# A change to a kernel

A Trainium2 kernel in Tile. Each change is traced through the code before it is run; then its result is given, and at the end why.

## The inputs

From the reference program:

~~~python
D_MODEL = 1024
BATCH = 1
SEQ = 512
DEPTH = 1
HEAD_DIM = 64
RMS_EPS = 1e-6
NEG_INF = -1e30
ATTN_SCALE = HEAD_DIM ** -0.5
POOL_WIDTH = 512
POOL_GROUPS = 4
POOL_GROUP_DIM = POOL_WIDTH // POOL_GROUPS
POOL_WINDOWS = (2, 4, 8, 16)
SWA_Q_HEADS = 8
SWA_KV_HEADS = 2
SWA_GROUP = SWA_Q_HEADS // SWA_KV_HEADS
SWA_WINDOW = 128
SWA_BLOCK = 128
SWA_WIDTH = SWA_Q_HEADS * HEAD_DIM
SWA_KV_WIDTH = SWA_KV_HEADS * HEAD_DIM
MOBA_HEADS = 8
MOBA_BLOCK = 256
MOBA_TOPK = 3
MOBA_Q_CHUNK = 64
MOBA_WIDTH = MOBA_HEADS * HEAD_DIM
N_BRANCH = 3
IN_SIZES = (POOL_WIDTH, POOL_WIDTH,
            SWA_WIDTH, SWA_KV_WIDTH, SWA_KV_WIDTH, SWA_WIDTH,
            MOBA_WIDTH, MOBA_WIDTH, MOBA_WIDTH, MOBA_WIDTH,
            N_BRANCH * D_MODEL)
IN_WIDTH = sum(IN_SIZES)
kernel_name = "hybrid_pool_swa_moba_gated_merge"
_drawn_inputs = setup_inputs
def setup_inputs(seed: int = 0) -> dict:
    key = jax.random.key(seed)
    ks = jax.random.split(key, 11)
    nrm = jax.random.normal
    x = nrm(ks[0], (BATCH, SEQ, D_MODEL), jnp.float32)
    norm_g = 1.0 + 0.05 * nrm(ks[1], (DEPTH, D_MODEL), jnp.float32)
    w_in = nrm(ks[2], (DEPTH, D_MODEL, IN_WIDTH), jnp.float32) * D_MODEL ** -0.5
    pool_w = nrm(ks[3], (DEPTH, POOL_GROUPS, POOL_GROUP_DIM, POOL_GROUP_DIM), jnp.float32) * POOL_GROUP_DIM ** -0.5
    pool_scale = 1.0 + 0.1 * nrm(ks[4], (DEPTH, POOL_WIDTH), jnp.float32)
    sink_logits = 0.5 * nrm(ks[5], (DEPTH, SWA_Q_HEADS), jnp.float32)
    w_proj_a = nrm(ks[6], (DEPTH, POOL_WIDTH, D_MODEL), jnp.float32) * POOL_WIDTH ** -0.5
    w_proj_b = nrm(ks[7], (DEPTH, SWA_WIDTH, D_MODEL), jnp.float32) * SWA_WIDTH ** -0.5
    w_proj_c = nrm(ks[8], (DEPTH, MOBA_WIDTH, D_MODEL), jnp.float32) * MOBA_WIDTH ** -0.5
    w_out = nrm(ks[9], (DEPTH, D_MODEL, D_MODEL), jnp.float32) * D_MODEL ** -0.5
    final_norm_g = 1.0 + 0.05 * nrm(ks[10], (D_MODEL,), jnp.float32)
    return {"x": x, "norm_g": norm_g, "w_in": w_in, "pool_w": pool_w, "pool_scale": pool_scale,
            "sink_logits": sink_logits, "w_proj_a": w_proj_a, "w_proj_b": w_proj_b,
            "w_proj_c": w_proj_c, "w_out": w_out, "final_norm_g": final_norm_g}
def setup_inputs(seed=0):
    import zlib
    import numpy as np
    out = dict(_drawn_inputs(seed))
    spreads = {}
    factors = {'sink_logits': 26.121}
    for name, (base, spread) in spreads.items():
        noise = np.random.default_rng([zlib.crc32(name.encode()), seed]).standard_normal(out[name].shape)
        drawn = base * np.exp(spread * noise) if base else spread * noise
        out[name] = __import__('jax').numpy.asarray(drawn.astype(out[name].dtype))
    for name, factor in factors.items():
        out[name] = (out[name] * factor).astype(out[name].dtype)
    return out
~~~

## The kernel

This version passes the check below.

~~~python
from contextlib import ExitStack
import concourse.bass as bass
import concourse.tile as tile
from concourse import mybir
from concourse._compat import with_exitstack
from concourse.masks import make_identity
F32 = mybir.dt.float32
F32R = mybir.dt.float32r
I32 = mybir.dt.int32
AF = mybir.ActivationFunctionType
OP = mybir.AluOpType
P = 128
D = 1024
S = 512
KT = D // P
NT = S // P
HD = 64
NEG = -1e30
BIG = 3e38
EPS = 1e-6
SCALE = HD ** -0.5
WINDOWS = (2, 4, 8, 16)
WIDTHS = (("ax", 512), ("az", 512), ("bq", 512), ("bk", 128), ("bv", 128), ("bz", 512),
          ("cq", 512), ("ck", 512), ("cv", 512), ("cz", 512), ("ga", D), ("gb", D), ("gc", D))
UNITS = ([("cq", i) for i in range(4)] + [("ck", 0), ("ck", 1)] + [("cv", i) for i in range(4)]
         + [("ck", 2), ("ck", 3), ("bk", 0), ("bv", 0)]
         + [(n, i) for n in ("bq", "ax", "az", "bz", "cz") for i in range(4)])
EARLY = 10
START, STEP = 57, 12
SCORE, NORM = (0, 1, 6, 6), 10
TURN_C, TURN_B = (15, 17, 21), (18, 21)
WEIGH = (27, 29)
VTURN, MIX = 12, 22
TAIL = 3
def weight_blocks():
    blocks = [(u, 1024) for u in UNITS]
    late = []
    for j in range(KT):
        blocks.append((("ga", j), 1024))
        if late:
            blocks.append((("wo", late.pop()), 1024))
        blocks += [(("gb", j), 1024), (("gc", j), 1024), (("pab", j), 1024), (("pc", j), 512)]
        if j < KT - TAIL:
            late.append(j)
    blocks += [(("wo", j), 1024) for j in range(KT - TAIL, KT)]
    return blocks
@with_exitstack
def trunk(ctx: ExitStack, tc: tile.TileContext, a, out: bass.AP):
    nc = tc.nc
    pool = ctx.enter_context(tc.tile_pool(name="sb", bufs=1))
    psum = ctx.enter_context(tc.tile_pool(name="ps", bufs=2, space=bass.MemoryType.PSUM))
    def const(name, shape, dt=F32):
        return pool.tile(shape, dt, name=name, tag=name, bufs=1)
    def t2(dt, name):
        return pool.tile([P, S], dt, name=name, tag="t2", bufs=35)
    def bank(tag, name):
        return psum.tile([P, 512], F32, name=name, tag=tag, bufs=2)
    blocks = weight_blocks()
    index = {name: n for n, (name, _) in enumerate(blocks)}
    raw_w, w_hi, w_lo = {}, {}, {}
    done = {"load": 0, "split": 0}
    def raw_tile(n):
        raw_w[n] = pool.tile([P, 1024], F32, name=f"wr{n}", tag="wr", bufs=4)
        return raw_w[n]
    def load_upto(n):
        while done["load"] <= min(n, len(blocks) - 1):
            m = done["load"]
            cols = blocks[m][1]
            nc.sync.dma_start(raw_tile(m)[:, :cols], a["w"][m][:, :cols])
            done["load"] += 1
    def parts_of(n):
        w_hi[n] = pool.tile([P, 1024], F32R, name=f"wh{n}", tag="wh", bufs=3)
        w_lo[n] = pool.tile([P, 1024], F32R, name=f"wl{n}", tag="wl", bufs=3)
    def split_cols(n, c):
        nc.scalar.copy(w_hi[n][:, c], raw_w[n][:, c])
        (nc.gpsimd if 4 <= n < 8 else nc.vector).tensor_sub(w_lo[n][:, c], raw_w[n][:, c], w_hi[n][:, c].bitcast(F32))
    def split_upto(n):
        while done["split"] <= min(n, len(blocks) - 1):
            m = done["split"]
            parts_of(m)
            split_cols(m, slice(0, blocks[m][1]))
            done["split"] += 1
            load_upto(m + 4)
    def weights(name, ahead=2):
        n = index[name]
        split_upto(n + ahead)
        return w_hi[n], w_lo[n]
    def split(src, name):
        hi, lo = t2(F32R, name + "h"), t2(F32R, name + "l")
        nc.scalar.copy(hi, src)
        nc.vector.tensor_sub(lo, src, hi.bitcast(F32))
        return hi, lo
    def mm3(ps, lh, ll, rh, rl, start, stop):
        nc.tensor.matmul(ps, lh, rh, start=start, stop=False)
        nc.tensor.matmul(ps, lh, rl, start=False, stop=False)
        nc.tensor.matmul(ps, ll, rh, start=False, stop=stop)
    opening = ctx.enter_context(ExitStack())
    opening.enter_context(tc.manual_schedule())
    one = const("one", [P, 1])
    nc.vector.memset(one, 1.0)
    nc.scalar.sqrt(one, one)
    zero = const("zero", [P, P])
    nc.vector.memset(zero, 0.0)
    warm = bank("T", "ps_warm")
    for n in range(2):
        nc.tensor.matmul(warm, zero, zero[:, 0:1].to_broadcast([P, 512]), start=True, stop=True)
    g_sb = const("g_sb", [P, KT])
    nc.scalar.dma_start(g_sb, a["norm_g"])
    xT = [t2(F32, f"xT{k}") for k in range(KT)]
    for n in range(2):
        raw_tile(n)
    for k in range(KT):
        nc.sync.dma_start(xT[k], a["xT"][:, k, :])
        if k % 2 == 0:
            c = slice(k * P, (k + 2) * P)
            for n in range(2):
                nc.sync.dma_start(raw_w[n][:, c], a["w"][n][:, c])
    done["load"] = 2
    load_upto(3)
    xn = pool.tile([P, NT, D], F32, name="xn", tag="v", bufs=1, padded_shape=[P, 5, 1024])
    for t in range(NT):
        nc.sync.dma_start(xn[:, t, :], a["x"][t * P:(t + 1) * P, :])
    sink_sb = const("sink_sb", [P, 8])
    nc.gpsimd.dma_start(sink_sb, bass.AP(tensor=a["sink"].tensor, offset=a["sink"].offset, ap=[[0, P], [1, 8]]))
    psc_sb = const("psc_sb", [P, 4])
    nc.gpsimd.dma_start(psc_sb, a["pool_scale"])
    ident = const("ident", [P, P])
    make_identity(nc, ident)
    mask_c = const("mask_c", [P, 512])
    nc.gpsimd.memset(mask_c, 0.0)
    nc.gpsimd.affine_select(out=mask_c[:, 384:], in_=mask_c[:, 384:], compare_op=OP.is_ge, fill=NEG,
                            base=0, pattern=[[-1, P]], channel_multiplier=1)
    mask_s = const("mask_s", [P, 256])
    nc.gpsimd.memset(mask_s, 0.0)
    nc.gpsimd.affine_select(out=mask_s[:, :P], in_=mask_s[:, :P], compare_op=OP.is_gt, fill=NEG,
                            base=0, pattern=[[1, P]], channel_multiplier=-1)
    nc.gpsimd.affine_select(out=mask_s[:, P:], in_=mask_s[:, P:], compare_op=OP.is_ge, fill=NEG,
                            base=0, pattern=[[-1, P]], channel_multiplier=1)
    count = const("count", [P, 16], I32)
    nc.gpsimd.iota(count, pattern=[[1, 16]], base=1, channel_multiplier=0)
    inv_count = const("inv_count", [P, 16])
    nsink = const("nsink", [P, 8])
    xg = []
    for n in range(2):
        parts_of(n)
    first = [bank("big", f"acc{n}") for n in range(2)]
    for k in range(KT):
        hi, lo = t2(F32R, f"xgh{k}"), t2(F32R, f"xgl{k}")
        nc.scalar.activation(hi, xT[k], AF.Copy, scale=g_sb[:, k:k + 1])
        nc.vector.scalar_tensor_tensor(lo, xT[k], g_sb[:, k:k + 1], hi.bitcast(F32),
                                       op0=OP.mult, op1=OP.subtract)
        xg.append((hi, lo))
        if k % 2 == 0:
            for n in range(2):
                split_cols(n, slice(k * P, (k + 2) * P))
        for n in range(2):
            c = slice(k * P, (k + 1) * P)
            mm3(first[n], w_hi[n][:, c], w_lo[n][:, c], hi, lo, k == 0, k == KT - 1)
    nc.vector.tensor_copy(inv_count, count)
    nc.vector.reciprocal(inv_count, inv_count)
    nc.vector.tensor_scalar_mul(nsink, sink_sb, -1.0)
    done["split"] = 2
    small = const("small", [P, 32])
    rstd = const("rstd", [P, NT])
    nscale = const("nscale", [P, NT])
    rstd_bc = const("rstd_bc", [P, S])
    hT = []
    def square(t):
        junk = pool.tile([P, 1280], F32, name=f"junk{t}", tag="p", bufs=2)
        nc.scalar.activation(junk[:, :D], xn[:, t, :], AF.Square, accum_out=small[:, t:t + 1])
    def norm_rows():
        nc.vector.tensor_scalar(small[:, 4:8], small[:, 0:4], 0.25 / D, 0.25 * EPS, op0=OP.mult, op1=OP.add)
        v, y, z = small[:, 4:8], small[:, 8:12], small[:, 12:16]
        nc.scalar.sqrt(y, v)
        nc.vector.reciprocal(z, y)
        nc.vector.tensor_mul(z, z, v)
        nc.vector.tensor_add(z, z, y)
        nc.vector.reciprocal(rstd, z)
        nc.vector.tensor_scalar_mul(nscale, rstd, -SCALE)
    def norm_bcast():
        ps = bank("T", "ps_bc")
        for t in range(NT):
            nc.tensor.transpose(ps[:, t * P:(t + 1) * P], rstd[:, t:t + 1].to_broadcast([P, P]), ident)
        nc.scalar.copy(rstd_bc, ps)
    def normed(k):
        tmp = t2(F32, f"ht{k}")
        nc.vector.scalar_tensor_tensor(tmp, xT[k], g_sb[:, k:k + 1], rstd_bc, op0=OP.mult, op1=OP.mult)
        hi, lo = const(f"hh{k}", [P, S], F32R), const(f"hl{k}", [P, S], F32R)
        nc.scalar.copy(hi, tmp)
        hT.append((hi, lo, tmp))
    def normed_rest(k):
        hi, lo, tmp = hT[k]
        nc.vector.tensor_sub(lo, tmp, hi.bitcast(F32))
        hT[k] = hi, lo
    parts, full = {}, {}
    pw = []
    vt = []
    def evacuate(u, ps):
        kind, i = u
        if kind == "ck" and UNITS.index(u) < EARLY:
            scaled = t2(F32, f"{kind}{i}s")
            nc.vector.tensor_mul(scaled, ps, rstd_bc)
            ps = scaled
        if kind in ("cq", "ck", "bq", "bk"):
            hi, lo = split(ps, f"{kind}{i}")
            two = pool.tile([P, 2, S], F32R, name=f"{kind}{i}two", tag="two", bufs=7)
            top, low = slice(0, HD), slice(HD, P)
            if kind[1] == "q":
                moves = ((top, 0, hi, top), (low, 0, lo, top), (low, 1, hi, low), (top, 1, lo, low))
                parts[u] = two
            else:
                moves = ((top, 0, hi, top), (low, 0, hi, top), (low, 1, hi, low), (top, 1, hi, low))
                parts[u] = two, lo
            for to, side, src, of in moves:
                nc.sync.dma_start(two[to, side, :].bitcast(F32), src[of, :].bitcast(F32))
        elif kind == "cz":
            full[u] = t2(F32, f"{kind}{i}")
            with tc.issue_after(exps[-1].ins):
                if i == 0:
                    for z in [(n, m) for n in ("az", "bz") for m in range(4)]:
                        nc.scalar.activation(full[z], full[z], AF.Silu)
                nc.scalar.activation(full[u], ps, AF.Silu)
        else:
            full[u] = t2(F32, f"{kind}{i}")
            nc.scalar.copy(full[u], ps)
            if kind == "ax":
                pool_windows(i)
    def value_tile():
        if not vt:
            vt.append(pool.tile([P, NT, 10, 2, HD], F32R, name="vt", tag="v", bufs=1))
        return vt[0]
    def keep_v(t, ps):
        p3 = ps.rearrange("p (h d) -> p h d", h=8)
        hi, lo = value_tile()[:, t, :8, 0, :], value_tile()[:, t, :8, 1, :]
        nc.scalar.activation(hi, p3, AF.Copy, scale=rstd[:, t:t + 1])
        nc.vector.scalar_tensor_tensor(lo, p3, rstd[:, t:t + 1], hi.bitcast(F32), op0=OP.mult, op1=OP.subtract)
    def turn_v(u):
        src = full.pop(u)
        ps = bank("T", "ps_v8")
        for t in range(NT):
            nc.tensor.transpose(ps[:, t * P:(t + 1) * P], src[:, t * P:(t + 1) * P], ident)
        p4 = ps.rearrange("p (t h d) -> p t h d", t=NT, h=2)
        for n in range(2):
            hi, lo = value_tile()[:, :, 8 + n, 0, :], value_tile()[:, :, 8 + n, 1, :]
            nc.scalar.copy(hi, p4[:, :, n, :])
            nc.vector.tensor_sub(lo, p4[:, :, n, :], hi.bitcast(F32))
    def pool_windows(i):
        w = WINDOWS[i]
        x = full.pop(("ax", i))
        cur, n = x, 1
        while n < w:
            nxt = t2(F32, f"xs{i}_{n}")
            nc.gpsimd.tensor_copy(nxt[:, :n], cur[:, :n])
            nc.vector.tensor_add(nxt[:, n:], cur[:, n:], cur[:, :S - n])
            cur, n = nxt, 2 * n
        pooled = t2(F32, f"pooled{i}")
        nc.vector.scalar_tensor_tensor(pooled, cur, 1.0 / w, x, op0=OP.mult, op1=OP.subtract)
        e = w - 1
        nc.vector.tensor_mul(pooled[:, :e], cur[:, :e], inv_count[:, :e])
        nc.vector.tensor_sub(pooled[:, :e], pooled[:, :e], x[:, :e])
        parts["pooled", i] = split(pooled, f"po{i}")
    def pool_mix(i):
        if not pw:
            pw_raw = t2(F32, "pw_raw")
            nc.gpsimd.dma_start(pw_raw, a["pool_w"])
            pw.extend(split(pw_raw, "pw"))
        ps = bank("PV", f"ps_mix{i}")
        c = slice(i * P, (i + 1) * P)
        mm3(ps, pw[0][:, c], pw[1][:, c], *parts["pooled", i], True, True)
        full["oa", i] = t2(F32, f"oa{i}")
        nc.scalar.activation(full["oa", i], ps, AF.Copy, scale=psc_sb[:, i:i + 1])
    heads, exps = {}, []
    class Head:
        pass
    def head(s):
        if s not in heads:
            h = heads[s] = Head()
            h.moba = s < 8
            n = s if h.moba else s - 8
            h.block, h.par = divmod(n, 2)
            h.rows = slice(h.par * HD, (h.par + 1) * HD)
            h.sink = h.block + 4 * h.par
            h.v = n if h.moba else 8 + h.par
            h.q = parts["cq" if h.moba else "bq", h.block]
            h.k = parts[("ck", h.block) if h.moba else ("bk", 0)]
            h.p = pool.tile([P, 1280], F32, name=f"p{s}", tag="p", bufs=2)
            h.st = pool.tile([P, 16], F32, name=f"st{s}", tag="st", bufs=4)
            h.pt, h.o = {}, None
        return heads[s]
    def place(h, i):
        if h.moba:
            return 64 * i * (i + 1), (i + 1) * P, 0
        return 256 * i, P if i == 0 else 256, max(0, i - 1) * P
    def score(s, i):
        h = head(s)
        at, n, k0 = place(h, i)
        wide = max(n, 192)
        ps = bank("S", f"ps_s{s}_{i}")
        qc, kc = slice(i * P, (i + 1) * P), slice(k0, k0 + wide)
        nc.tensor.matmul(ps[:, :wide], h.q[:, h.par, qc], h.k[0][:, h.par, kc], start=True, stop=False)
        nc.tensor.matmul(ps[:, :wide], h.q[h.rows, h.par, qc], h.k[1][h.rows, kc], start=False, stop=True)
        dst = h.p[:, at:at + n]
        if h.moba:
            mask, scale, least = mask_c[:, 512 - n:], nscale[:, i:i + 1], BIG
        else:
            mask, scale, least = mask_s[:, 256 - n:], -SCALE, nsink[:, h.sink:h.sink + 1]
        nc.vector.tensor_tensor_reduce(out=dst, in0=ps[:, :n], in1=mask, scale=scale, scalar=least,
                                       op0=OP.add, op1=OP.min, accum_out=h.st[:, i:i + 1])
        exps.append(nc.scalar.activation(dst, dst, AF.Exp, bias=h.st[:, i:i + 1], scale=-1.0,
                                         accum_out=h.st[:, 4 + i:5 + i]))
        if i == NT - 1 and not h.moba:
            exps[-1] = nc.scalar.activation(h.st[:, 8:12], h.st[:, 0:4], AF.Exp, bias=sink_sb[:, h.sink:h.sink + 1])
    def normalise(s):
        h = head(s)
        if not h.moba:
            nc.vector.tensor_add(h.st[:, 4:8], h.st[:, 4:8], h.st[:, 8:12])
        nc.vector.reciprocal(h.st[:, 12:16], h.st[:, 4:8])
        for i in range(NT):
            at, n, _ = place(h, i)
            dst = h.p[:, at:at + n]
            nc.vector.tensor_scalar_mul(dst, dst, h.st[:, 12 + i:13 + i])
    def turn(s, b):
        h = head(s)
        if h.moba:
            cells = ([(0, i) for i in range(4)], [(1, i) for i in range(1, 4)],
                     [(2, 2), (2, 3), None, (3, 3)])[b]
        else:
            cells = ([(0, 0), (0, 1), (2, 2), (2, 3)], [(1, 1), (1, 2), None, (3, 3)])[b]
        ps = bank("T", f"ps_t{s}_{b}")
        x, gap = 0, None
        for cell in cells:
            if cell is None:
                gap = x
                x += 64
                continue
            j, i = cell
            at, n, k0 = place(h, i)
            off = at + j * P - k0
            nc.tensor.transpose(ps[:, x:x + P], h.p[:, off:off + P], ident)
            x += P
        hi, lo = t2(F32R, f"pth{s}_{b}"), t2(F32R, f"ptl{s}_{b}")
        if gap is None:
            spans = [slice(0, x)]
        else:
            spans = [slice(0, gap), slice(gap + 64, x)]
            for t in (hi, lo):
                nc.gpsimd.memset(t[:, gap:gap + 64].bitcast(F32), 0.0)
        for c in spans:
            nc.scalar.copy(hi[:, c], ps[:, c])
            nc.vector.tensor_sub(lo[:, c], ps[:, c], hi[:, c].bitcast(F32))
        h.pt[b] = hi, lo
    def weigh(s, half):
        h = head(s)
        if h.moba:
            steps = [(0, 0, 0, 512, 0), (1, 1, 0, 384, 128), (2, 2, 0, 256, 256), (2, 3, 256, 192, 320)]
        else:
            steps = [(0, 0, 0, 256, 0), (0, 2, 256, 256, 256), (1, 1, 0, 256, 128), (1, 3, 256, 192, 320)]
        if h.o is None:
            h.o = bank("PV", f"ps_o{s}")
        for n in (0, 1) if half == 0 else (2, 3):
            b, j, x, w, q0 = steps[n]
            v = vt[0][:, j, h.v, :, :]
            for e in range(2):
                nc.tensor.matmul(h.o[:, q0:q0 + w], v, h.pt[b][e][:, x:x + w],
                                 start=n == 0 and e == 0, stop=n == 3 and e == 1)
        if half == 1:
            kind = "oc" if h.moba else "ob"
            if h.par == 0:
                full[kind, h.block] = t2(F32, f"{kind}{h.block}")
            rest = t2(F32, f"rest{s}")
            nc.scalar.copy(rest[:HD, :], h.o[HD:, :])
            nc.vector.tensor_add(full[kind, h.block][h.rows, :], h.o[:HD, :], rest[:HD, :])
    todo = {}
    def at(chunk, f, *args):
        todo.setdefault(chunk, []).append((f, args))
    chunk_of = {u: KT * n for n, u in enumerate(UNITS)}
    for n, c in ((2, 15), (3, 16), (4, 22), (5, 28), (6, 34), (7, 40), (8, 49), (9, 57), (10, 65), (11, 73)):
        at(c, split_upto, n)
    for n, c in ((0, 17), (1, 18)):
        at(c, evacuate, UNITS[n], first[n])
    for t, c in enumerate((19, 21, 23, 25)):
        at(c, square, t)
    at(27, norm_rows)
    at(32, norm_bcast)
    for k in range(KT):
        at(32 + 3 + 5 * k, normed, k)
        at(32 + 5 + 5 * k, normed_rest, k)
    for u in UNITS:
        if u[0] == "bv":
            at(chunk_of[u] + VTURN, turn_v, u)
        if u[0] == "ax":
            at(chunk_of[u] + MIX, pool_mix, u[1])
    for s in range(16):
        c = START + STEP * s
        for i, d in enumerate(SCORE):
            at(c + d, score, s, i)
        at(c + NORM, normalise, s)
        for b, d in enumerate(TURN_C if s < 8 else TURN_B):
            at(c + d, turn, s, b)
        for half, d in enumerate(WEIGH):
            at(c + d, weigh, s, half)
    chunk = 15
    def tick():
        nonlocal chunk
        for f, args in todo.pop(chunk, ()):
            f(*args)
        chunk += 1
    tick()
    for n, u in enumerate(UNITS[2:], 2):
        if n == 6:
            opening.close()
        src = xg if n < EARLY else hT
        wh, wl = weights(u, 0 if n < EARLY else 2)
        if u[0] == "cv":
            if u[1] == 0:
                vb = [bank(("big", "PV")[t // 2], f"acc_v{t}") for t in range(NT)]
            for m in range(8):
                k, t = 2 * u[1] + m // 4, m % 4
                tc_, c = slice(t * P, (t + 1) * P), slice(m // 4 * 512, (m // 4 + 1) * 512)
                mm3(vb[t], src[k][0][:, tc_], src[k][1][:, tc_], wh[:, c], wl[:, c], k == 0, k == KT - 1)
                if k == KT - 1:
                    keep_v(t, vb[t])
                tick()
            continue
        ps = bank("big" if n >= 6 else "PV" if n < 4 else "S", f"acc_{u[0]}{u[1]}")
        for k in range(KT):
            c = slice(k * P, (k + 1) * P)
            mm3(ps, wh[:, c], wl[:, c], src[k][0], src[k][1], k == 0, k == KT - 1)
            if k == KT - 1:
                evacuate(u, ps)
            tick()
    assert not todo, sorted(todo)
    acc = pool.tile([P, NT, D], F32, name="acc", tag="v", bufs=1, padded_shape=[P, 5, 1024])
    for t in range(NT):
        nc.gpsimd.dma_start(acc[:, t, :], a["x"][t * P:(t + 1) * P, :])
    fg_sb = [t2(F32, f"fg{n}") for n in range(2)]
    for n in range(2):
        nc.gpsimd.dma_start(fg_sb[n], bass.AP(tensor=a["fg"].tensor, offset=a["fg"].offset + n * 512,
                                              ap=[[0, P], [1, 512]]))
    y = {}
    def gated(n, i):
        o, z = full["o" + n, i], full[n + "z", i]
        nc.vector.tensor_mul(o, o, z)
        y[n, i] = split(o, f"y{n}{i}")
    def gate(n, j, sig, m):
        wh, wl = weights(("g" + n, j))
        ps = bank("big", f"ps_g{n}{j}")
        for k in range(KT):
            c = slice(k * P, (k + 1) * P)
            mm3(ps, wh[:, c], wl[:, c], *hT[k], k == 0, k == KT - 1)
        sig.append(t2(F32, f"sig{n}{j}"))
        last_sig = nc.scalar.activation(sig[m], ps, AF.Sigmoid)
        if (n, j) == ("c", KT - 1):
            with tc.issue_after(last_sig.ins):
                nc.scalar.sqrt(one, one)
    merged = {}
    def project(j, sig):
        m = t2(F32, f"m{j}")
        for b, n in enumerate("abc"):
            if b < 2:
                wh, wl = weights(("pab", j))
                at0 = b * 512
            else:
                wh, wl = weights(("pc", j))
                at0 = 0
            ps = bank("T", f"ps_p{n}{j}")
            for i in range(4):
                c = slice(at0 + i * P, at0 + (i + 1) * P)
                mm3(ps, wh[:, c], wl[:, c], *y[n, i], i == 0, i == 3)
            sg = sig[b]
            if b == 0:
                nc.vector.tensor_mul(m, ps, sg)
            else:
                t = t2(F32, f"t{n}{j}")
                nc.vector.tensor_mul(t, ps, sg)
                nc.vector.tensor_add(m, m, t)
        merged[j] = split(m, f"mg{j}")
    turns = [0]
    def out_bank(name):
        turns[0] += 1
        return bank(("S", "PV")[turns[0] % 2], name)
    def project_out(j):
        wh, wl = weights(("wo", j))
        for t in range(NT):
            for hf in range(2):
                ps = out_bank(f"ps_y{j}_{t}{hf}")
                tc_, c = slice(t * P, (t + 1) * P), slice(hf * 512, (hf + 1) * 512)
                mm3(ps, merged[j][0][:, tc_], merged[j][1][:, tc_], wh[:, c], wl[:, c], True, True)
                nc.vector.tensor_add(acc[:, t, c], acc[:, t, c], ps)
    for j in range(KT):
        sig = []
        gate("a", j, sig, 0)
        if j == 0:
            for i in range(4):
                gated("a", i)
        if 0 < j <= KT - TAIL:
            project_out(j - 1)
        gate("b", j, sig, 1)
        if j == 0:
            for i in range(4):
                gated("b", i)
        gate("c", j, sig, 2)
        if j == 0:
            for i in range(4):
                gated("c", i)
        project(j, sig)
    last = range(KT - TAIL, KT)
    wo = [weights(("wo", j)) for j in last]
    accs = {}
    ss = const("ss", [P, 48])
    prod = {}
    def tail_mm(t, hf, js, lo=0, hi=512):
        tc_, c = slice(t * P, (t + 1) * P), slice(hf * 512 + lo, hf * 512 + hi)
        if (t, hf, lo) not in accs:
            accs[t, hf, lo] = bank({0: "S", 1: "PV", 2: "T", 3: "big"}[t] if lo == 0 else "S", f"ps_z{t}{hf}{lo}")
        for j in js:
            mm3(accs[t, hf, lo][:, :hi - lo], merged[j][0][:, tc_], merged[j][1][:, tc_],
                wo[j - last[0]][0][:, c], wo[j - last[0]][1][:, c], j == last[0], j == last[-1])
    def col(t, n):
        return ss[:, 12 * t + n:12 * t + n + 1]
    def tail_sum(t, hf, part, lo=0, hi=512):
        c = slice(hf * 512 + lo, hf * 512 + hi)
        add = nc.vector.tensor_add(acc[:, t, c], acc[:, t, c], accs[t, hf, lo][:, :hi - lo])
        junk = pool.tile([P, 1280], F32, name=f"sq{t}{part}", tag="p", bufs=2)
        nc.scalar.activation(junk[:, lo:hi], acc[:, t, c], AF.Square, accum_out=col(t, part))
        v = nc.vector.tensor_scalar(col(t, 3 + part), col(t, part), 0.25 / D, 0.25 * EPS if part == 0 else
                                    col(t, 2 + part), op0=OP.mult, op1=OP.add)
        return add, v
    def tail_mul(t, hf, eng, lo=0, hi=512):
        if lo == 0:
            prod[t, hf] = t2(F32, f"yo{t}{hf}")
        eng.tensor_mul(prod[t, hf][:, lo:hi], acc[:, t, hf * 512 + lo:hf * 512 + hi], fg_sb[hf][:, lo:hi])
    def tail_factor(t, part):
        v, y, z, r = col(t, 3 + part), col(t, 6), col(t, 7), col(t, 8)
        nc.scalar.sqrt(y, v)
        nc.vector.reciprocal(z, y)
        nc.vector.scalar_tensor_tensor(z, z, v, y, op0=OP.mult, op1=OP.add)
        nc.vector.reciprocal(r, z)
    def tail_store(t):
        rows = slice(t * P, (t + 1) * P)
        nc.vector.tensor_scalar_mul(prod[t, 1], prod[t, 1], col(t, 8))
        nc.scalar.activation(prod[t, 0], prod[t, 0], AF.Copy, scale=col(t, 8))
        for hf in (1, 0):
            nc.sync.dma_start(out[rows, hf * 512:(hf + 1) * 512], prod[t, hf])
    for t, hf in ((0, 0), (0, 1), (1, 0), (1, 1)):
        tail_mm(t, hf, last[:-1])
    for t, hf in ((0, 0), (0, 1), (1, 0), (1, 1)):
        tail_mm(t, hf, last[-1:])
        tail_sum(t, hf, hf)
        tail_mul(t, hf, nc.vector if t == 1 else nc.gpsimd)
    tail_mm(2, 0, last)
    tail_sum(2, 0, 0)
    tail_mul(2, 0, nc.gpsimd)
    tail_factor(0, 1)
    tail_factor(1, 1)
    tail_store(0)
    tail_mm(2, 1, last)
    tail_sum(2, 1, 1)
    tail_mul(2, 1, nc.gpsimd)
    tail_store(1)
    tail_factor(2, 1)
    tail_mm(3, 0, last)
    tail_sum(3, 0, 0)
    tail_mm(3, 1, last, 0, 256)
    tail_sum(3, 1, 1, 0, 256)
    tail_mm(3, 1, last, 256, 512)
    add, v = tail_sum(3, 1, 2, 256, 512)
    tail_store(2)
    tail_mul(3, 0, nc.gpsimd)
    with tc.issue_after(add.ins):
        tail_mul(3, 1, nc.vector, 0, 256)
    with tc.issue_after(v.ins):
        tail_mul(3, 1, nc.vector, 256, 512)
    tail_factor(3, 2)
    tail_store(3)
def _layout(x, norm_g, w_in, pool_w, pool_scale, sink_logits, w_proj_a, w_proj_b, w_proj_c, w_out,
            final_norm_g):
    import numpy as np
    f = lambda v: np.asarray(v)
    x, w_in, w_out = f(x)[0], f(w_in)[0], f(w_out)[0]
    cols, o = {}, 0
    for n, width in WIDTHS:
        cols[n] = w_in[:, o:o + width]
        o += width
    def pairs(v, axis):
        s = list(v.shape)
        s[axis:axis + 1] = [2, 4, HD]
        return np.swapaxes(v.reshape(s), axis, axis + 1).reshape(v.shape)
    cols["bq"], cols["bz"] = pairs(cols["bq"], 1), pairs(cols["bz"], 1)
    proj = {"a": f(w_proj_a)[0], "b": pairs(f(w_proj_b)[0], 0), "c": f(w_proj_c)[0]}
    def block(w, j):
        k = w.shape[0] // P
        return w[:, j * P:(j + 1) * P].reshape(k, P, P).transpose(1, 0, 2).reshape(P, k * P)
    blocks = weight_blocks()
    w = np.zeros((len(blocks), P, 1024), x.dtype)
    for n, ((kind, j), width) in enumerate(blocks):
        if kind == "pab":
            w[n, :, :512], w[n, :, 512:] = block(proj["a"], j), block(proj["b"], j)
        elif kind == "pc":
            w[n, :, :512] = block(proj["c"], j)
        elif kind == "wo":
            w[n] = w_out[j * P:(j + 1) * P, :]
        elif kind == "cv":
            w[n] = cols[kind][2 * j * P:2 * (j + 1) * P].reshape(2, P, 512).transpose(1, 0, 2).reshape(P, 1024)
        else:
            w[n] = block(cols[kind], j)
    return {
        "x": x,
        "xT": x.T.reshape(KT, P, S).transpose(1, 0, 2),
        "norm_g": f(norm_g)[0].reshape(KT, P).T,
        "w": w,
        "pool_w": f(pool_w)[0].transpose(1, 0, 2).reshape(P, 512),
        "pool_scale": f(pool_scale)[0].reshape(4, P).T,
        "sink": f(sink_logits)[0],
        "fg": f(final_norm_g),
    }
def kernel(**inputs):
    import numpy as _np
    import concourse.bacc as _bacc
    import concourse.tile as _tile
    from concourse import mybir as _mybir
    from concourse.bass_utils import run_bass_kernel_spmd as _run
    nc = _bacc.Bacc("TRN2", target_bir_lowering=False, num_devices=1)
    arrays, args = {}, {}
    for name, v in _layout(**inputs).items():
        v = _np.ascontiguousarray(v)
        arrays[f"in_{name}"] = v
        args[name] = nc.dram_tensor(f"in_{name}", v.shape, _mybir.dt.from_np(v.dtype), kind="ExternalInput").ap()
    out = nc.dram_tensor("out_0", (S, D), _mybir.dt.float32, kind="ExternalOutput").ap()
    with _tile.TileContext(nc) as tc:
        trunk(tc, args, out)
    r = _run(nc, [arrays], core_ids=[0])
    return r.results[0]["out_0"].reshape(1, S, D)
~~~

## The check

Each version is built for the chip and then run in the instruction-level simulator with its race detector on. The run must end, and the outputs must be finite and agree with the reference within bounds. A version can fail by a data race, a semaphore race, a deadlock, NaN or inf, wrong values, a read of memory that it has not written, or a refusal by the build. The simulator fills memory that was never written with NaN and refuses most reads of bytes that still belong to an earlier tile. Tile gives a tile its slot at its first write; tiles of one tag take their slots in the order in which the code first writes them, while other ready work may be reordered; a deadlock over slots is found when the kernel is built. The race detector takes semaphore waits and drains, with what follows from them, as order. Queue order serves between TensorE's matmuls and transposes, except in the row-tile case below; on another engine it does not order a compute instruction's write after an earlier compute instruction's read, whatever the distance. It also counts as data races, when nothing orders them, two engines on one PSUM bank and 32-partition quadrant, reads included; two matmuls from different row tiles of one tiling mode into one bank and quadrant; and two Pool instructions in which different Q7 cores both read or both write the same 16 partitions, the cores being counted from each operand's start partition. A wait on an engine's compute instruction covers its earlier compute instructions. Most reads of SBUF or PSUM bytes last written under another tensor's name are refused, padding included.

## Change 1, to the kernel above

~~~diff
--- before.py
+++ after.py
@@ -52,7 +52,7 @@
     def const(name, shape, dt=F32):
         return pool.tile(shape, dt, name=name, tag=name, bufs=1)
     def t2(dt, name):
-        return pool.tile([P, S], dt, name=name, tag="t2", bufs=35)
+        return pool.tile([P, S], dt, name=name, tag="t2", bufs=31)
     def bank(tag, name):
         return psum.tile([P, 512], F32, name=name, tag=tag, bufs=2)
     blocks = weight_blocks()
@@ -203,15 +203,18 @@
             ps = scaled
         if kind in ("cq", "ck", "bq", "bk"):
             hi, lo = split(ps, f"{kind}{i}")
-            two = pool.tile([P, 2, S], F32R, name=f"{kind}{i}two", tag="two", bufs=7)
+            def pair(part):
+                return pool.tile([P, 2, S], F32R, name=f"{kind}{i}{part}", tag="two", bufs=9)
             top, low = slice(0, HD), slice(HD, P)
             if kind[1] == "q":
-                moves = ((top, 0, hi, top), (low, 0, lo, top), (low, 1, hi, low), (top, 1, lo, low))
-                parts[u] = two
+                two = parts[u] = pair("two")
+                moves = ((two, top, 0, hi, top), (two, low, 0, lo, top),
+                         (two, low, 1, hi, low), (two, top, 1, lo, low))
             else:
-                moves = ((top, 0, hi, top), (low, 0, hi, top), (low, 1, hi, low), (top, 1, hi, low))
-                parts[u] = two, lo
-            for to, side, src, of in moves:
+                his, los = parts[u] = pair("his"), pair("los")
+                moves = [(two, to, side, src, of) for two, src in ((his, hi), (los, lo))
+                         for to, side, of in ((top, 0, top), (low, 0, top), (low, 1, low), (top, 1, low))]
+            for two, to, side, src, of in moves:
                 nc.sync.dma_start(two[to, side, :].bitcast(F32), src[of, :].bitcast(F32))
         elif kind == "cz":
             full[u] = t2(F32, f"{kind}{i}")
@@ -298,7 +301,7 @@
         ps = bank("S", f"ps_s{s}_{i}")
         qc, kc = slice(i * P, (i + 1) * P), slice(k0, k0 + wide)
         nc.tensor.matmul(ps[:, :wide], h.q[:, h.par, qc], h.k[0][:, h.par, kc], start=True, stop=False)
-        nc.tensor.matmul(ps[:, :wide], h.q[h.rows, h.par, qc], h.k[1][h.rows, kc], start=False, stop=True)
+        nc.tensor.matmul(ps[:, :wide], h.q[:, h.par, qc], h.k[1][:, h.par, kc], start=False, stop=True)
         dst = h.p[:, at:at + n]
         if h.moba:
             mask, scale, least = mask_c[:, 512 - n:], nscale[:, i:i + 1], BIG
~~~

### Trace

**Step 1. The hunks.**
- Hunk 1: the `t2` tag falls from `bufs=35` to `bufs=31`. Each slot is 512 × 4 = 2048 bytes per partition.
- Hunk 2: tag `two` rises from 7 to 9 slots of 4096 bytes. Each q unit still takes one `two` tile. Each k unit now takes two, `his` and `los`, filled by eight sync DMAs instead of four, and `lo` of a k unit is no longer kept in `parts`.
- Hunk 3: the second score matmul takes all 128 rows of q and of `h.k[1][:, h.par, kc]`.

**Step 2. Space.** `t2` shrinks by 4 × 2048 = 8192 bytes and `two` grows by 2 × 4096 = 8192. The SBUF total is unchanged.

**Step 3. Do the new operands give the right product?** For par 0, side 0 of q holds qhi(top) on the top rows and qlo(top) on the low rows. `his` side 0 holds khi(top) on both halves, and `los` side 0 holds klo(top) on both.
- The first matmul sums qhi·khi + qlo·khi. The second now sums qhi·klo + qlo·klo. The old one gave qhi·klo, so the added term is tiny and belongs to the exact product.
- For par 1, q side 1 has hi(low) on the low rows and lo(low) on the top rows. `los` side 1 has lo(low) on both halves, so the pairing holds.
- All eight destinations, (two tiles) × (top, low) × (sides 0, 1), are written before a score reads them. The `for two, ...` inside the comprehension has its own scope, and the later loop rebinds `two` only after `parts[u]` is stored.
- Both matmuls now span 128 rows, so no change of row tile occurs inside the accumulation group.

Values close as correct.

**Step 4. Do 9 `two` slots suffice for 18 tiles?** Unit n is evacuated at chunk 8n+7 from n=2 on; cq0 and cq1 come at 17 and 18.
- cq0..cq3, ck0 (2), ck1 (2): 8 tiles by chunk 47.
- ck2 (n=10, chunk 87) brings the count to 10. Heads 0 and 1 score at 57..63 and 69..75, which frees cq0 and both ck0 tiles: 9 + 3 = 12 allowed.
- ck3 (chunk 95) brings 12, which just fits.
- bk (chunk 103) brings 14. Heads 2 and 3 end at chunk 99 and free three more: 15 allowed.
- bq0 (chunk 119) is the 15th. bq1 (chunk 127) is the 16th, after heads 4 and 5 end at 123: 18 allowed. bq2 and bq3 make 17 and 18.

In each case the releasing reads stand earlier in the code, so the tag cannot block itself.

**Step 5. Do 31 `t2` slots suffice in the opening and in the heads?**
- Opening: xT 8 + xg 16 = 24. Adding `scaled`, hi, lo and one `ht` gives at most 28, with xT shrinking from chunk 35 on.
- Chunk 264: oa, oc, ob, az, bz at 4 each = 20, cz0..cz2 = 3, head 15's turned tiles = 4, `rest` = 1. That is 28.
- After chunk 271: 24 tiles in `full`.

Both places fit in 31.

**Step 6. And in the merge loop?** `fg_sb` takes 2 tiles, read only by `tail_mul`. `gated` replaces each o, z pair by a hi, lo pair, so `y` ends as 3 × 4 × 2 = 24 tiles, read by every `project` through j=7. The permanent load is 26.
- j=0: `sig` 3 makes 29. `nc.vector.tensor_mul(m, ps, sg)` writes `m` while `sig[0]` is being read: 30. The later `t` tiles and the split stay at or below 30.
- j=1: `merged[0]` 2 + sig a = 29. `project_out(0)` then releases `merged[0]`. With sig b, sig c and m the count is 30.
- j=5: `project_out(4)` runs because `0 < j <= KT - TAIL` with KT − TAIL = 5. The peak is again 30, and `merged[5]` is left behind.
- j=6: the condition is false, so nothing releases `merged[5]`. The count is 24 + 2 + 2 = 28, sig a6 29, sig b6 30, sig c6 31. Then `m6` is the 32nd tile.

The old 35 covered this, and also j=7: 24 + 2 + 4 + 3 + 1 = 34.

**Step 7. Can reordered work free a slot for `m6`?** Every holder is checked, since the loop lies outside the manual schedule and ready work may move.
- `sig[0]` of j=6 is read by the write of `m6` itself, so it cannot go first.
- `sig[1]` and `sig[2]` are read by the multiplies that write `tb6` and `tc6`. Those are later tiles of the same tag, so they take slots after `m6`.
- `merged[5]` is read by `tail_mm` for all rows. Row 2 needs a `T` bank, and its chain contains `merged[7]`, so it stands behind `m6`.
- `fg_sb` is read by `tail_mul`, on `acc` after `tail_sum`, whose sums need `merged[7]`.
- `y` has its last reads in `project(7)`, whose matmuls write tag `T`. That tag has two banks. `ps_pa6` is held until the multiply that writes `m6` reads it, and `ps_pb6` until the one that writes `tb6`. `ps_pc6` therefore waits, and `ps_pa7` comes after it in tag order. No `y` tile can be released.

So `m6` waits for a slot, every slot waits for work behind `m6`, and the circle is closed.

**Step 8. Does the dropped k `lo` pay for the four slots?** The old `lo` tiles of ck0..ck3 and bk were last read by `score`. Head 15 scores at 237..243, so all were gone before the merge loop. The saving falls in the head phase and the shortage in the merge loop, so it does not help there.

**Step 9. Weighing.** The pairing, the `two` ring and the space total are sound. The fault is the `t2` count at j=6: 32 tiles live at once against 31 slots, with no holder releasable on any schedule. A deadlock over slots is expected to be found at the build, before any value is computed.

Verdict before the run: it deadlocks (chance of passing: 4 in 100).

### Result

The version deadlocked.

~~~text
DeadlockException: Deadlock detected!
Tile m6_4037 (needed by I-4057, InstTensorTensor from kernel.py::475) is waiting for a slot of tag 't2' of pool 'sb' (bufs=31); all of that tag's slots are held by fg0_2672, fg1_2673, mg5h_3934, mg5l_3935, siga6_3969, sigb6_4002, sigc6_4035, ya0h_2710, ya0l_2711, ya1h_2715, ya1l_2716, ya2h_2720, ya2l_2721, ya3h_2725, ya3l_2726, yb0h_2763, yb0l_2764, yb1h_2768, yb1l_2769, yb2h_2773, yb2l_2774, yb3h_2778, yb3l_2779, yc0h_2816, yc0l_2817, yc1h_2821, yc1l_2822, yc2h_2826, yc2l_2827, yc3h_2831, yc3l_2832.
Tile ps_pc6_4080 (needed by I-4081, InstMatmult from kernel.py::94) is waiting for a slot of tag 'T' of pool 'ps' (bufs=2); all of that tag's slots are held by ps_pa6_4044, ps_pb6_4058.
Tile ps_gc7_4170 (needed by I-4171, InstMatmult from kernel.py::94) is waiting for a slot of tag 'big' of pool 'ps' (bufs=2); all of that tag's slots are held by ps_ga7_4106, ps_gb7_4139.
Tile wh78_4166 (needed by I-4168, InstTensorCopy from kernel.py::75) is waiting for a slot of tag 'wh' of pool 'sb' (bufs=3); all of that tag's slots are held by wh73_4004, wh76_4100, wh77_4133.
If the tiles on a line above must be live at the same time, raise bufs= for their tag or give some of them another tag.
  line 633, in kernel: with _tile.TileContext(nc) as tc:
~~~

## Trying a fix

Steps 6 and 7 found this: `m6` is the 32nd tile against `bufs=31`; the 31 holders are 24 `y`, two `fg`, `mg5h`, `mg5l` and `siga6`, `sigb6`, `sigc6`. Moving the `sig` tiles to tag `two`, idle after the heads, supplies slots without more space.

~~~diff
--- before.py
+++ after.py
@@ -452,5 +452,5 @@
             c = slice(k * P, (k + 1) * P)
             mm3(ps, wh[:, c], wl[:, c], *hT[k], k == 0, k == KT - 1)
-        sig.append(t2(F32, f"sig{n}{j}"))
+        sig.append(pool.tile([P, S], F32, name=f"sig{n}{j}", tag="two", bufs=9))
         last_sig = nc.scalar.activation(sig[m], ps, AF.Sigmoid)
         if (n, j) == ("c", KT - 1):
~~~

At j=6, `t2` holds 28 tiles before `m6`; `m6`, `tb6` and `tc6` bring 31, which just fits, and the split needs no more. At j=7 the load is 30, but the eight `ya` tiles are released before `m7` is written. The first `sig` tiles follow `bq3two` in tag `two`, where only finished head reads are needed. Space stays equal. The exact fit and earlier gate scheduling are the remaining risks; passing is likely. Chance of passing: 90 in 100.

The patched version passed the check.

The run confirms the build and the values: tag `two` takes the `sig` tiles and 31 `t2` slots suffice, though the patched version was not run on a chip. It does not prove that fewer slots would fail. The patch cures the fault and keeps every hunk of the change. A `sig` tile fills only half of its 4096-byte `two` slot, and `t2` has no spare slot at j=6.

## Why change 1 failed

The deciding rule is that a tag's slots are granted in first-write order, so a full tag stays shut when each holder is released only by work behind the tile that waits. Steps 6 and 7 apply it to `m6`. The passing kernel had the same loop, but its 35 slots covered the 32 tiles at `m6` and the 24 + 2 + 4 + 3 = 33 that can be held when the matmuls of `ps_pa7` begin, before any `ya` tile goes.

On a chip. The build stops while the instructions are being ordered, so no program exists and nothing reaches a chip.

The trace in hindsight. The forecast before the first run was right; steps 6 and 7 decided it. Step 6 is false where it ends with "j=7: 24 + 2 + 4 + 3 + 1 = 34": the multiply that writes `m7` reads `ps_pa7`, whose matmuls are the last readers of the eight `ya` tiles, so they can go before `m7` is written. Step 5 is false at "Chunk 264 ... `rest` = 1". `rest` is written in `weigh` with half 1, at 237 + 29 = 266, and it reads `h.o` after the last matmul on the turned tiles. Chunk 264 therefore holds 27, not 28, and the fit in 31 stands. The result settles the doubt over reordering, since no ready work freed a slot. The message's `ps_gc7` and `wh78` lines are likely consequences: `siga7` and `sigb7` queue behind `m6`, and `wh73`, the block `pc6`, is kept for the matmuls into `ps_pc6`.

To carry over. When a shared tag's slots are cut, count the live tiles of that tag in every phase that uses it, not only in the one where the change frees tiles, and especially the loop trips where a release such as `project_out` stops being called.
